# A change to a kernel

A Trainium2 kernel in raw Bass. Each change is traced through the code before it is run; then its result is given, and at the end why.

## The inputs

From the reference program:

~~~python
D_MODEL = 1024
BATCH = 1
SEQ = 512
DEPTH = 2
H_ATTN = 8
D_ATTN = 64
ATTN_QK = H_ATTN * 2 * D_ATTN
ATTN_V = H_ATTN * 2 * D_ATTN
Q_BLOCK = 128
N_BUCKETS = 32
MAX_DISTANCE = 128
H_MLSTM = 4
DK_MLSTM = 128
DV_MLSTM = 256
MLSTM_QK = H_MLSTM * DK_MLSTM
MLSTM_V = H_MLSTM * DV_MLSTM
N_MLSTM_GATES = 4
CONV_WIDTH = 3
MLSTM_CHUNK = 64
D_FF = ((8 * D_MODEL // 3 + 255) // 256) * 256
EPS = 1e-6
SPLIT_SIZES = (ATTN_QK, ATTN_QK, ATTN_V, MLSTM_QK, MLSTM_QK, MLSTM_V, MLSTM_V,
               N_MLSTM_GATES * H_MLSTM, D_MODEL, D_MODEL)
D_IN = 2 * ATTN_QK + ATTN_V + 2 * MLSTM_QK + 2 * MLSTM_V + N_MLSTM_GATES * H_MLSTM + 2 * D_MODEL
kernel_name = 'hybrid_diffattn_mlstm_encoder'
_drawn_inputs = setup_inputs
def setup_inputs(seed: int = 0) -> dict:
    key = jax.random.key(seed)
    ks = jax.random.split(key, 24)
    nrm = jax.random.normal
    D = D_MODEL
    def gain(k, n):
        return 1.0 + 0.05 * nrm(k, (DEPTH, n), jnp.float32)
    ib = 0.1 * nrm(ks[13], (DEPTH, 2, H_MLSTM), jnp.float32)
    fb = jnp.linspace(3.0, 6.0, H_MLSTM, dtype=jnp.float32) + 0.1 * nrm(ks[14], (DEPTH, 2, H_MLSTM), jnp.float32)
    return {
        'x': nrm(ks[0], (BATCH, SEQ, D), jnp.float32),
        'rel_bias': 0.5 * nrm(ks[1], (N_BUCKETS, H_ATTN), jnp.float32),
        'ln_mix_pre': gain(ks[2], D),
        'ln_mix_post': gain(ks[3], D),
        'ln_ffn_pre': gain(ks[4], D),
        'ln_ffn_post': gain(ks[5], D),
        'w_in': nrm(ks[6], (DEPTH, D, D_IN), jnp.float32) * D ** -0.5,
        'lambda_q1': 0.1 * nrm(ks[7], (DEPTH, D_ATTN), jnp.float32),
        'lambda_k1': 0.1 * nrm(ks[8], (DEPTH, D_ATTN), jnp.float32),
        'lambda_q2': 0.1 * nrm(ks[9], (DEPTH, D_ATTN), jnp.float32),
        'lambda_k2': 0.1 * nrm(ks[10], (DEPTH, D_ATTN), jnp.float32),
        'attn_subln': gain(ks[11], 2 * D_ATTN),
        'mlstm_conv': nrm(ks[12], (DEPTH, CONV_WIDTH, 2 * MLSTM_QK), jnp.float32) * CONV_WIDTH ** -0.5,
        'mlstm_gate_bias': jnp.concatenate([ib, fb], axis=1),
        'mlstm_norm': gain(ks[15], MLSTM_V),
        'w_branch_attn': nrm(ks[16], (DEPTH, ATTN_V, D), jnp.float32) * ATTN_V ** -0.5,
        'w_branch_mlstm': nrm(ks[17], (DEPTH, MLSTM_V, D), jnp.float32) * MLSTM_V ** -0.5,
        'w_out': nrm(ks[18], (DEPTH, D, D), jnp.float32) * D ** -0.5,
        'w_gate_up': nrm(ks[19], (DEPTH, D, 2 * D_FF), jnp.float32) * D ** -0.5,
        'w_down': nrm(ks[20], (DEPTH, D_FF, D), jnp.float32) * D_FF ** -0.5,
    }
def setup_inputs(seed=0):
    import zlib
    import numpy as np
    out = dict(_drawn_inputs(seed))
    spreads = {}
    factors = {'lambda_q2': 3.392}
    for name, (base, spread) in spreads.items():
        noise = np.random.default_rng([zlib.crc32(name.encode()), seed]).standard_normal(out[name].shape)
        drawn = base * np.exp(spread * noise) if base else spread * noise
        out[name] = __import__('jax').numpy.asarray(drawn.astype(out[name].dtype))
    for name, factor in factors.items():
        out[name] = (out[name] * factor).astype(out[name].dtype)
    return out
~~~

## The kernel

This version passes the check below. Parts that the changes do not touch are left out, as marked.

~~~python
import math
from contextlib import ExitStack, contextmanager
import concourse.bass as bass
from concourse import mybir
F32 = mybir.dt.float32
F32R = mybir.dt.float32r
ALU = mybir.AluOpType
ACT = mybir.ActivationFunctionType
P = 128
D = 1024
T = 512
KC = D // P
TB = T // P
HA = 8
DA = 64
HM = 4
DK = 128
DV = 256
DFF = 2816
FC = DFF // P
# ... lines 21 to 24 left out
U_GATE = 0
U_ATT = U_GATE + 2
U_MLSTM = U_ATT + 3 * HA
U_MERGE = U_MLSTM + 6 * HM
U_OUT = U_MERGE + 4 * KC
U_FFN = U_OUT + KC
U_DOWN = U_FFN + 2 * FC
UNITS = U_DOWN + 3 * KC
RAW_SLOTS = 4
SPLIT_SLOTS = 2
# ... lines 35 to 42 left out
TOEP_SIZE = (P + 1) * 2 * T
class Count:
    def __init__(self):
        self.base, self.k = 0, 0
    def next(self, n=1):
        self.k += n
        return self.base + self.k
    def now(self):
        return self.base + self.k
# ... lines 52 to 62 left out
def hybrid_encoder(nc, depth, x_in, stream, small_in, rel_in, onehot_in, rows_dram, toep_dram, out):
    ctx = ExitStack()
    with ctx:
        sem = lambda name: ctx.enter_context(nc.semaphore(name))
        free = [nc.sbuf_base + (-nc.sbuf_base) % 64]
        def place(name, shape, dt, at=None):
            n = 4
            for s in shape[1:]:
                n *= s
            n += -n % 64
            off = free[0] if at is None else at
            if at is None:
                free[0] += n
            return nc.alloc_sbuf_tensor_at(name, shape, dt, offset=off), off + n
        def new(name, shape, dt=F32):
            return place(name, shape, dt)[0]
        ident = new("ident", [P, P])
        ones = new("ones", [P, T])
# ... lines 81 to 83 left out
        mask_fw = new("mask_fw", [P, P])
        mask_bw = new("mask_bw", [P, P])
        small_all = new("small_all", [P, depth, SMALL])
        small = new("small", [P, SMALL])
        lam = new("lam", [P, 8])
        raw = [new(f"raw{i}", [P, D]) for i in range(RAW_SLOTS)]
        w_hi = [new(f"w_hi{i}", [P, D], F32R) for i in range(SPLIT_SLOTS)]
        w_lo = [new(f"w_lo{i}", [P, D], F32R) for i in range(SPLIT_SLOTS)]
        x = new("x", [P, KC, T])
        h_at = free[0]
        h_hi = new("h_hi", [P, KC, T], F32R)
        h_lo = new("h_lo", [P, KC, T], F32R)
        y, _ = place("y", [P, KC, T], F32, h_at)
# ... lines 97 to 102 stand in the diff
        m_at = free[0]
        m_hi = new("m_hi", [P, KC, T], F32R)
        m_lo = new("m_lo", [P, KC, T], F32R)
# ... lines 106 to 109 left out
        s_tile = [new(f"s{i}", [P, T]) for i in range(8)]
        q_t = [new(f"q_t{i}", [P, T]) for i in range(2)]
# ... lines 112 to 118 stand in the diff
        for i in range(2):
            t_, at = place(f"v_tok{i}", [P, TB, P], F32, at)
            v_tok.append(t_)
# ... lines 122 to 127 stand in the diff
        at = work_at
        gates = []
# ... lines 130 to 133 left out
        at = work_at
# ... lines 135 to 138 left out
        masked, masked_at = [], at
# ... lines 140 to 142 left out
        qm, at = place("qm", [P, T], F32, at)
        km, at = place("km", [P, T], F32, at)
# ... lines 145 to 148 left out
        vm, at = place("vm", [P, TB, DV + 1], F32, at)
# ... lines 150 to 153 left out
        hm, at = place("hm", [P, TB, DV], F32, at)
        hp, at = place("hp", [P, 8], F32, at)
        hg, at = place("hg", [P, 2, 2, TB], F32, at)
        sel, at = place("sel", [P, 2, P], F32, at)
        dn, at = place("dn", [P, 4, TB], F32, at)
        assert at <= nc.sbuf_usable_end, at
        free[0] = max(free[0], at)
        at = work_at
        g_hi, at = place("g_hi", [P, KC, T], F32R, at)
        g_lo, at = place("g_lo", [P, KC, T], F32R, at)
# ... lines 164 to 169 left out
        f_hi, at = place("f_hi", [P, FC, T], F32R, mix_at)
        f_lo, at = place("f_lo", [P, FC, T], F32R, at)
        sil = []
        for i in range(2):
            t_, at = place(f"sil{i}", [P, T], F32, at)
            sil.append(t_)
        pf, at = place("pf", [P, T], F32, at)
# ... lines 177 to 183 stand in the diff
        oa = ctx.enter_context(nc.psum_tensor("oa", [P, T], F32))
        mi = ctx.enter_context(nc.psum_tensor("mi", [P, T], F32))
        s_raw = [sem(f"raw_full{i}") for i in range(RAW_SLOTS)]
        s_hi = sem("w_hi_done")
        s_split = sem("w_split_done")
        s_unit = [sem(f"unit_done{i}") for i in range(2)]
        s_pj_free = [sem(f"pj_free{i}") for i in range(2)]
        s_sc_free = [sem(f"sc_free{i}") for i in range(2)]
        s_tp_free = [sem(f"tp_free{i}") for i in range(2)]
        s_oa_free = sem("oa_free")
        s_mi_free = sem("mi_free")
# ... lines 195 to 200 stand in the diff
        s_sq = sem("square_ready")
        s_squsd = sem("square_summed")
# ... lines 203 to 205 left out
        s_h = sem("h_chunk_ready")
        s_act = sem("act_chain")
        s_dve = sem("dve_chain")
# ... lines 209 to 220 left out
        s_vtr = sem("v_transposed")
        s_vtok = sem("v_tokens_ready")
        s_sc = sem("scores_done")
        s_max = sem("row_max_ready")
        s_exp = sem("exp_ready")
        s_a = sem("a_ready")
        s_atr = sem("a_transposed")
        s_at = sem("a_t_ready")
        s_pv = sem("pv_done")
        s_sqa = sem("head_square_ready")
        s_ssa = sem("head_square_summed")
        s_ra = sem("head_rinv_ready")
        s_ao = sem("head_output_ready")
        s_hpar = sem("mlstm_head_params_ready")
        s_bc = sem("stabiliser_broadcast")
        s_mask = sem("masked_ready")
        s_dexp = sem("decay_ready")
        s_cv = sem("conv_ready")
        s_qm = sem("silu_ready")
# ... lines 240 to 251 left out
        s_sg = sem("merge_sigmoid_ready")
        s_mg = sem("merged_ready")
# ... lines 254 to 259 stand in the diff
        block = ctx.enter_context(nc.Block())
        @block.sync
# ... lines 262 to 267 stand in the diff
                    sp.dma_start(raw[s][:], stream[bass.ds(i * RAW_SLOTS + s, 1), :, :].rearrange("a p n -> (a p) n")).then_inc(s_raw[s], 16)
        @block.gpsimd
        def _(pool):
            pool.memset(ident[:], 0.0).then_inc(s_pool, 1)
            pool.memset(mask_fw[:], 0.0).then_inc(s_pool, 1)
            pool.memset(mask_bw[:], 0.0).then_inc(s_pool, 1)
            pool.memset(ones[:], 1.0).then_inc(s_const, 1)
# ... lines 275 to 301 left out
        def _(pe):
            pj_use = [Count(), Count()]
            sc_use = [Count(), Count()]
            tp_use = [Count(), Count()]
            oa_use, mi_use = Count(), Count()
# ... lines 307 to 313 stand in the diff
            pe.wait_ge(s_in, 64)
            for i in range(2):
# ... lines 316 to 351 stand in the diff
            def taken(bank):
# ... lines 353 to 382 stand in the diff
                         oa_use: 2, mi_use: 2, hparn: 1, qmn: 1, vmtokn: 2, amn: 1, hnn: 1}
            per_layer = {pj_use[0]: 71, pj_use[1]: 71,
# ... lines 385 to 391 stand in the diff
                pe.wait_ge(s_lam_in, lamn.next())
# ... lines 393 to 401 stand in the diff
                    pe.wait_ge(s_ready, cnt.next())
# ... lines 403 to 429 stand in the diff
                        taken(e)
                        for j in range(TB):
                            mm = pe.transpose(tp[e][:, j * P:(j + 1) * P], vm_t[e][:, j * P:(j + 1) * P], ident[:])
                        mm.then_inc(s_vmtr, 1)
                    pe.wait_ge(s_qm, qmn.next())
                    for jb in range(TB):
                        pe.wait_ge(s_sc_free[jb % 2], sc_use[jb % 2].next())
# ... lines 437 to 453 left out
                    for e in range(2):
                        pe.wait_ge(s_sc_free[e], sc_use[e].next())
                        for tb in range(TB):
                            mm = pe.transpose(sc[e][:, tb * P:(tb + 1) * P], hm[:, tb, e * P:(e + 1) * P], ident[:])
                        mm.then_inc(s_htr, 1)
                mon.next(2 * HM)
                with loop(pe, KC, {pj_use[0]: 2, pj_use[1]: 2}) as i:
                    tile(l, U_MERGE, h_hi, h_lo, i * 4)
                    tile(l, U_MERGE + 1, h_hi, h_lo, i * 4)
                    pe.wait_ge(s_mo, mon.now())
                    tile(l, U_MERGE + 2, a_hi, a_lo, i * 4)
                    tile(l, U_MERGE + 3, m_hi, m_lo, i * 4)
# ... lines 466 to 478 stand in the diff
                pe.wait_ge(s_ff, ffn.next(FC))
                for j in range(KC):
                    pe.wait_ge(s_pj_free[j % 2], pj_use[j % 2].next())
# ... lines 482 to 490 stand in the diff
            def link(ins):
# ... lines 492 to 497 stand in the diff
            act.dma_start(relt[:], rel_in).then_inc(s_in, 16)
            act.dma_start(small_all[:], small_in.rearrange("l p c -> p l c")).then_inc(s_in, 16)
            act.wait_ge(s_const, 7)
            for i in range(2):
# ... lines 502 to 513 stand in the diff
                act.activation(sq[k % 2][:], src, ACT.Square).then_inc(s_sq, 1)
            def rinv_from_mi(width, ready):
                link(act.activation(rinv[:], mi[:], ACT.Ln, scale=1.0 / width, bias=eps[:]))
                act.sem_inc(s_mi_free, 1)
                act.activation(rinv[:], rinv[:], ACT.Exp, scale=-0.5).then_inc(ready, 1)
            def norm_before():
                for k in range(KC):
                    act.wait_ge(s_x, xn.next())
                    square(x[:, k, :], k)
                act.wait_ge(s_squsd, squsd.next(KC))
                rinv_from_mi(D, s_rinv)
                for k in range(KC):
                    act.wait_ge(s_hf, hfn.next())
                    act.activation(h_hi[:, k, :], hf[k % 3][:], ACT.Copy).then_inc(s_hhi, 1)
# ... lines 528 to 535 stand in the diff
                ins = act.activation(dst, pj[u % 2][:], func, scale=scale, bias=bias_ap)
                if done is None:
                    ins.then_inc(s_pj_free[u % 2], 1)
                else:
                    link(ins)
                    act.sem_inc(s_pj_free[u % 2], 1)
                    act.sem_inc(done, 1)
            def load_bias(h, passed, b):
                act.dma_start(bias[b][:], toep_dram[bass.ds(passed + h, 1), P - 1:P - 1 + P * 2 * T].rearrange(
                    "a (p n) -> (a p) n", p=P)[:, 0:TOEP]).then_inc(s_bias[b], 16)
            tpi = [0]
            def from_tp(dst, done, cnt, s_full):
# ... lines 548 to 552 left out
                act.sem_inc(done, 1)
            def qkv(l, h, extra):
                p = h % 2
                u = U_ATT + 3 * h
                evac(l, u, extra, q_t[p][:], scale=DA ** -0.5)
                evac(l, u + 1, extra, k_t[p][:])
                evac(l, u + 2, extra, v_t[:])
            def v_tokens(p):
# ... lines 561 to 567 stand in the diff
                act.wait_ge(s_lam_sum, lamn.next())
                link(act.activation(lam[:, 2:4], mi[:, 0:2], ACT.Exp))
                act.sem_inc(s_mi_free, 1)
                act.sem_inc(s_lam_exp, 1)
# ... lines 572 to 574 left out
                link(act.activation(g_abs[:], g_f[:], ACT.Abs))
                link(act.activation(g_abs[:], g_abs[:], ACT.Exp, scale=-1.0))
# ... lines 577 to 613 stand in the diff
                        act.wait_ge(s_mask, maskn.next())
                        for jb in range(TB):
# ... lines 616 to 619 left out
                            if rest.stop > rest.start:
                                act.activation(tile_[:, rest], tp[d][:, rest], ACT.Exp, bias=b)
                            last = act.activation(tile_[:, me], masked[d][:, jb, :], ACT.Exp, bias=b)
# ... lines 623 to 632 stand in the diff
                        act.wait_ge(s_vmtr, vmtrn.next())
                        link(act.activation(vm[:, :, e * P:(e + 1) * P],
                                            tp[e][:].rearrange("p (b n) -> p b n", b=TB), ACT.Copy))
                        act.sem_inc(s_tp_free[e], 1)
                        act.sem_inc(s_vmtok, 1)
                    evac(l, U_MLSTM + 4, h * 3, sig_o[0][:], func=ACT.Sigmoid)
                    for tb in range(TB):
                        act.wait_ge(s_hm, hmn.next())
                        last = act.activation(sq[tb // 2][:, tb % 2 * DV:(tb % 2 + 1) * DV], hm[:, tb, :], ACT.Square, accum_out=dn[:, 2, tb:tb + 1])
# ... lines 642 to 658 left out
            act.wait_ge(s_x, xn.next(KC))
# ... lines 660 to 662 left out
        def _(dve):
            chain = Count()
            def link(ins):
# ... lines 666 to 672 stand in the diff
                return t_[:, bass.ds(i, 1), :].rearrange("p a t -> p (a t)")
            def norm_before(g):
                dve.wait_ge(s_rinv, rinvn.next())
                def low(k):
                    dve.wait_ge(s_hhi, hhin.next())
                    dve.tensor_tensor(h_lo[:, k, :], hf[k % 3][:], h_hi[:, k, :].bitcast(F32),
                                      ALU.subtract).then_inc(s_h, 1)
                for k in range(KC):
                    if k >= 3:
                        dve.wait_ge(s_h, hn.next())
                    dve.scalar_tensor_tensor(out=hf[k % 3][:], in0=x[:, k, :], scalar=small[:, g + k:g + k + 1],
                                             in1=rinv[:], op0=ALU.mult, op1=ALU.mult).then_inc(s_hf, 1)
# ... lines 685 to 688 left out
            def norm_after(l, last_units, g):
                for j, u in enumerate(last_units):
                    dve.wait_ge(s_unit[u % 2], unit(l, u))
# ... lines 692 to 707 stand in the diff
            with loop(dve, depth, per_layer) as l:
                link(dve.tensor_scalar(small[:], small_all[:, bass.ds(l, 1), :].rearrange("p a c -> p (a c)"),
                                       1.0, None, ALU.mult))
                dve.tensor_tensor(lam[:, 0:2], small[:, C_LQ1:C_LQ1 + 2], small[:, C_LK1:C_LK1 + 2],
                                  ALU.mult).then_inc(s_lam_in, 1)
# ... lines 713 to 728 left out
                dve.tensor_tensor(g_fm[:], cum_f[:], m_run[:], ALU.add).then_inc(s_gfm, 1)
                dve.tensor_scalar(neg_m[:], m_run[:], -1.0, None, ALU.mult).then_inc(s_grel, 1)
# ... lines 731 to 739 stand in the diff
                        dve.memset(junk[:], 0.0)
                        link(dve.tensor_tensor_reduce(out=s_tile[t][:], in0=sc[t % 2][:],
                                                      in1=bias[b][:, T - P - qb * P:2 * T - P - qb * P],
                                                      scale=1.0, scalar=-3e38, op0=ALU.add, op1=ALU.max,
                                                      accum_out=stat[:, 0, t:t + 1]))
# ... lines 745 to 772 stand in the diff
                        for d in range(2):
                            dve.tensor_scalar(hg[:, g, d, :], src[:, :, bass.ds(h + 32 * d, 1)].rearrange("p b a -> p (b a)"),
                                              1.0, None, ALU.mult)
                    dve.memset(vm[:, :, DV:DV + 1], 1.0)
                    for d in range(2):
# ... lines 778 to 787 stand in the diff
                        link(dve.tensor_scalar(cv[:], bank[:], hp[:, 3 * j + 1:3 * j + 2], None, ALU.mult))
                        link(dve.scalar_tensor_tensor(out=cv[:, 1:T], in0=bank[:, 0:T - 1], scalar=hp[:, 3 * j:3 * j + 1],
                                                      in1=cv[:, 1:T], op0=ALU.mult, op1=ALU.add))
                        link(dve.scalar_tensor_tensor(out=cv[:, 0:T - 1], in0=bank[:, 1:T],
                                                      scalar=hp[:, 3 * j + 2:3 * j + 3],
# ... lines 793 to 798 stand in the diff
                        for d in range(2):
                            r = slice(jb * P, T) if d == 0 else slice(0, (jb + 1) * P)
                            t_ = d_tile[4 * d + jb]
                            last = dve.scalar_tensor_tensor(out=t_[:, r], in0=sc[jb % 2][:, r], scalar=DK ** -0.5,
                                                            in1=t_[:, r], op0=ALU.mult, op1=ALU.mult)
                        if jb < TB - 1:
                            last.then_inc(s_sc_free[jb % 2], 1)
# ... lines 806 to 808 left out
                    for tb in range(TB):
                        dve.wait_ge(s_num, numn.next(2))
                        f, b_ = (oa, mi) if tb % 2 == 0 else (tp[0], tp[1])
                        for d, bank in enumerate((f, b_)):
                            last = dve.tensor_scalar(dn[:, d, tb:tb + 1], bank[:, DV:DV + 1], -1.0,
# ... lines 814 to 941 left out
    rows_dram = nc.dram_tensor("rows_scratch", (HA, 2 * T), F32, kind="Internal").ap()
    toep_dram = nc.dram_tensor("toeplitz_scratch", (HA, TOEP_SIZE), F32, kind="Internal").ap()
# ... lines 944 to 947 left out
~~~

## The check

Each version is built for the chip and then run in the instruction-level simulator with its race detector on. The run must end, and the outputs must be finite and agree with the reference within bounds. A version can fail by a data race, a semaphore race, a deadlock, NaN or inf, wrong values, a read of memory that it has not written, or a refusal by the build. The simulator fills memory that was never written with NaN and refuses most reads of bytes that still belong to an earlier tile. The race detector takes semaphore waits and drains, with what follows from them, as order. Queue order serves between TensorE's matmuls and transposes, except in the row-tile case below; on another engine it does not order a compute instruction's write after an earlier compute instruction's read, whatever the distance. It also counts as data races, when nothing orders them, two engines on one PSUM bank and 32-partition quadrant, reads included; two matmuls from different row tiles of one tiling mode into one bank and quadrant; and two Pool instructions in which different Q7 cores both read or both write the same 16 partitions, the cores being counted from each operand's start partition. A wait on an engine's compute instruction covers its earlier compute instructions. Most reads of SBUF or PSUM bytes last written under another tensor's name are refused, padding included.

## Change 1, to the kernel above

~~~diff
--- before.py
+++ after.py
@@ -97,6 +97,7 @@
         sq = [new(f"sq{i}", [P, T]) for i in range(2)]
         hf = [new(f"hf{i}", [P, T]) for i in range(3)]
         rinv = new("rinv", [P, T])
+        acc = hf[2]
         mix_at = free[0]
         a_hi = new("a_hi", [P, KC, T], F32R)
         a_lo = new("a_lo", [P, KC, T], F32R)
@@ -112,7 +113,7 @@
         k_t = [new(f"k_t{i}", [P, T]) for i in range(2)]
         v_t = new("v_t", [P, T])
         sqa = new("sqa", [P, T])
-        stat = new("stat", [P, 4, 8])
+        stat = new("stat", [P, 5, 8])
         junk = new("junk", [P, 1])
         at = m_at
         v_tok, a_t, bias = [], [], []
@@ -122,6 +123,7 @@
         for i in range(TB):
             t_, at = place(f"a_t{i}", [P, T], F32, at)
             a_t.append(t_)
+        rows_at = at
         for i in range(2):
             t_, at = place(f"bias{i}", [P, TOEP], F32, at)
             bias.append(t_)
@@ -177,7 +179,7 @@
         assert at <= nc.sbuf_usable_end, at
         onehot, at = place("onehot", [N_BUCKETS, 2 * T], F32, work_at)
         relt, at = place("relt", [N_BUCKETS, HA], F32, at)
-        rows, at = place("rows", [HA, 2 * T], F32, at)
+        rows, _ = place("rows", [HA, 2 * T], F32, rows_at)
         pj = [ctx.enter_context(nc.psum_tensor(f"pj{i}", [P, T], F32)) for i in range(2)]
         sc = [ctx.enter_context(nc.psum_tensor(f"sc{i}", [P, T], F32)) for i in range(2)]
         tp = [ctx.enter_context(nc.psum_tensor(f"tp{i}", [P, T], F32)) for i in range(2)]
@@ -195,6 +197,7 @@
         s_const = sem("const_done")
         s_in = sem("inputs_in")
         s_rel = sem("rel_rows_done")
+        s_rows = sem("rows_copied")
         s_rowd = sem("rows_in_dram")
         s_toep = sem("toeplitz_in_dram")
         s_x = sem("x_chunk_ready")
@@ -254,6 +257,10 @@
         s_sil = sem("silu_gate_ready")
         s_ff = sem("ffn_chunk_ready")
         s_y = sem("y_ready")
+        s_sqy = sem("output_square_ready")
+        s_sqacc = sem("output_square_added")
+        s_acc = sem("output_squares_ready")
+        s_accsum = sem("output_squares_summed")
         s_out = sem("out_written")
         def unit(l, u, extra=0):
             return l * (UNITS // 2) + (u // 2 + 1) + extra
@@ -262,6 +269,12 @@
         def _(sp):
             for s in range(RAW_SLOTS):
                 sp.dma_start(raw[s][:], stream[s]).then_inc(s_raw[s], 16)
+            sp.wait_ge(s_rows, 1)
+            sp.dma_start(rows_dram, rows[:]).then_inc(s_rowd, 16)
+            sp.wait_ge(s_rowd, 16)
+            for h in range(HA):
+                skew = bass.AP(toep_dram.tensor, h * TOEP_SIZE, [[2 * T + 1, P], [1, 2 * T]])
+                sp.dma_start(skew, rows_dram[h:h + 1, :].to_broadcast([P, 2 * T])).then_inc(s_toep, 16)
             with sp.Fori(1, depth * UNITS // RAW_SLOTS) as i:
                 for s in range(RAW_SLOTS):
                     sp.wait_ge(s_split, i * RAW_SLOTS + (s + 1 - RAW_SLOTS))
@@ -307,7 +320,7 @@
             sqn, hn, vtokn, an, atn, sqan = (Count() for _ in range(6))
             lamn, greln, gemn = Count(), Count(), Count()
             hparn, qmn, vmtokn, amn, hnn = (Count() for _ in range(5))
-            mon, mgn, ffn = Count(), Count(), Count()
+            mon, mgn, ffn, accn = Count(), Count(), Count(), Count()
             for s in [*s_pj_free, *s_sc_free, *s_tp_free, s_oa_free, s_mi_free]:
                 pe.sem_inc(s, 1)
             pe.wait_ge(s_const, 7)
@@ -316,36 +329,49 @@
                 pe.wait_ge(s_sc_free[i], sc_use[i].next())
                 mm = pe.matmul(sc[i][0:HA, :], relt[:], onehot[:, i * T:(i + 1) * T], start=True, stop=True)
                 mm.then_inc(s_rel, 1)
-            def product(l, u, uoff, bank, hi, lo, blocks, k0=0, first=True, last=True, chunk_wait=None):
+            def block_product(bank, b, k, hi, lo, kk, first, last):
+                w = slice(k * P, (k + 1) * P)
+                pe.matmul(pj[bank][:], w_hi[b][:, w], hi[:, kk, :], start=first, stop=False)
+                pe.matmul(pj[bank][:], w_hi[b][:, w], lo[:, kk, :], start=False, stop=False)
+                return pe.matmul(pj[bank][:], w_lo[b][:, w], hi[:, kk, :], start=False, stop=last)
+            def product(l, u, uoff, bank, hi, lo, blocks, k0=0, first=True, last=True, at_chunk=None, chunk0=0):
                 b = u % 2
                 pe.wait_ge(s_split, l * UNITS + uoff + (u + 1))
                 for k in range(blocks):
-                    if chunk_wait is not None:
-                        pe.wait_ge(s_h, chunk_wait.next())
-                    w = slice(k * P, (k + 1) * P)
-                    pe.matmul(pj[bank][:], w_hi[b][:, w], hi[:, k0 + k, :], start=first and k == 0, stop=False)
-                    pe.matmul(pj[bank][:], w_hi[b][:, w], lo[:, k0 + k, :], start=False, stop=False)
-                    mm = pe.matmul(pj[bank][:], w_lo[b][:, w], hi[:, k0 + k, :], start=False,
-                                   stop=last and k == blocks - 1)
+                    for work in (at_chunk or {}).get(chunk0 + k, ()):
+                        work()
+                    mm = block_product(bank, b, k, hi, lo, k0 + k, first and k == 0, last and k == blocks - 1)
                 mm.then_inc(s_unit[b], 1)
-            def tile(l, u, hi, lo, uoff=0, chunk_wait=None):
+            def tile(l, u, hi, lo, uoff=0, at_chunk=None, chunk0=0):
                 pe.wait_ge(s_pj_free[u % 2], pj_use[u % 2].next())
-                product(l, u, uoff, u % 2, hi, lo, KC, chunk_wait=chunk_wait)
-            def sum_square(k, sqn):
+                product(l, u, uoff, u % 2, hi, lo, KC, at_chunk=at_chunk, chunk0=chunk0)
+            def tile_pair(l, u):
+                for d in range(2):
+                    pe.wait_ge(s_pj_free[d], pj_use[d].next())
+                    pe.wait_ge(s_split, l * UNITS + (u + d + 1))
+                for k in range(KC):
+                    pe.wait_ge(s_h, hn.next())
+                    for d in range(2):
+                        mm = block_product(d, d, k, h_hi, h_lo, k, k == 0, k == KC - 1)
+                        if k == KC - 1:
+                            mm.then_inc(s_unit[d], 1)
+            def sum_square(k):
                 if k == 0:
                     pe.wait_ge(s_mi_free, mi_use.next())
                 pe.wait_ge(s_sq, sqn.next())
                 pe.matmul(mi[:], ones[:, 0:P], sq[k % 2][:], start=k == 0, stop=k == KC - 1).then_inc(s_squsd, 1)
-            def proj(l, h, hoff=0):
+            def sum_output():
+                pe.wait_ge(s_acc, accn.next())
+                pe.wait_ge(s_mi_free, mi_use.next())
+                pe.matmul(mi[:], ones[:, 0:P], acc[:], start=True, stop=True).then_inc(s_accsum, 1)
+            def proj(l, h, hoff=0, at_chunk=None):
                 for j in range(3):
-                    tile(l, U_ATT + 3 * h + j, h_hi, h_lo, 3 * hoff)
+                    tile(l, U_ATT + 3 * h + j, h_hi, h_lo, 3 * hoff, at_chunk, j * KC)
             tpi = [0]
-            def transpose4(srcs, done, ready, ready_sem):
+            def transpose4(srcs, done):
                 b = tpi[0] % 2
                 tpi[0] += 1
                 pe.wait_ge(s_tp_free[b], tp_use[b].next())
-                if ready_sem is not None:
-                    pe.wait_ge(ready_sem, ready)
                 for j, src in enumerate(srcs):
                     mm = pe.transpose(tp[b][:, j * P:(j + 1) * P], src, ident[:])
                 mm.then_inc(done, 1)
@@ -353,30 +379,45 @@
                 pe.wait_ge(s_pj_free[bank], pj_use[bank].now() + 1)
             def v_transpose(h):
                 taken(h % 2)
-                transpose4([v_t[:, j * P:(j + 1) * P] for j in range(TB)], s_vtr, None, None)
-            def scores(p):
-                taken(0)
-                taken(1)
-                for t in range(8):
-                    qb, c = t // 2, t % 2
-                    pe.wait_ge(s_sc_free[t % 2], sc_use[t % 2].next())
+                transpose4([v_t[:, j * P:(j + 1) * P] for j in range(TB)], s_vtr)
+            def scores(p, qb):
+                for c in range(2):
+                    pe.wait_ge(s_sc_free[c], sc_use[c].next())
                     r = slice(c * DA, (c + 1) * DA)
-                    pe.matmul(sc[t % 2][:], q_t[p][r, qb * P:(qb + 1) * P], k_t[p][r, :],
+                    pe.matmul(sc[c][:], q_t[p][r, qb * P:(qb + 1) * P], k_t[p][r, :],
                               start=True, stop=True).then_inc(s_sc, 1)
-            def attend(p):
-                for kb in range(TB):
-                    transpose4([s_tile[2 * qb][:, kb * P:(kb + 1) * P] for qb in range(TB)], s_atr,
-                               an.next(TB) if kb == 0 else None, s_a if kb == 0 else None)
-                pe.wait_ge(s_vtok, vtokn.next())
-                pe.wait_ge(s_oa_free, oa_use.next())
-                for kb in range(TB):
-                    pe.wait_ge(s_at, atn.next())
-                    mm = pe.matmul(oa[:], v_tok[p][:, kb, :], a_t[kb][:], start=kb == 0, stop=kb == TB - 1)
-                mm.then_inc(s_pv, 1)
+            def a_transpose(kb):
+                if kb == 0:
+                    pe.wait_ge(s_a, an.next(TB))
+                transpose4([s_tile[2 * qb][:, kb * P:(kb + 1) * P] for qb in range(TB)], s_atr)
+            def values(p, kb):
+                if kb == 0:
+                    pe.wait_ge(s_vtok, vtokn.next())
+                    pe.wait_ge(s_oa_free, oa_use.next())
+                pe.wait_ge(s_at, atn.next())
+                mm = pe.matmul(oa[:], v_tok[p][:, kb, :], a_t[kb][:], start=kb == 0, stop=kb == TB - 1)
+                if kb == TB - 1:
+                    mm.then_inc(s_pv, 1)
             def head_sum():
                 pe.wait_ge(s_sqa, sqan.next())
                 pe.wait_ge(s_mi_free, mi_use.next())
                 pe.matmul(mi[:], ones[:, 0:P], sqa[:], start=True, stop=True).then_inc(s_ssa, 1)
+            def step(l, h, hoff=0, before=True):
+                p = h % 2
+                at = {2: [lambda: v_transpose(h)]}
+                for qb in range(TB):
+                    at.setdefault(8 + 4 * qb, []).append(lambda qb=qb: scores(p, qb))
+                if before:
+                    for kb in range(TB):
+                        at.setdefault(4 + kb, []).append(lambda kb=kb: a_transpose(kb))
+                        at.setdefault(6 + kb, []).append(lambda kb=kb: values(1 - p, kb))
+                    at[14] = [head_sum]
+                if h < HA - 1:
+                    proj(l, h + 1, hoff, at)
+                else:
+                    for c in sorted(at):
+                        for work in at[c]:
+                            work()
             per_pair = {pj_use[0]: 3, pj_use[1]: 3, sc_use[0]: 8, sc_use[1]: 8, tp_use[0]: 5, tp_use[1]: 5,
                         oa_use: 2, mi_use: 2, vtokn: 2, an: 8, atn: 8, sqan: 2}
             per_mlstm = {pj_use[0]: 3, pj_use[1]: 3, sc_use[0]: 3, sc_use[1]: 3, tp_use[0]: 4, tp_use[1]: 4,
@@ -385,7 +426,7 @@
                          sc_use[0]: 32 + 4 * 3 + 1, sc_use[1]: 32 + 4 * 3 + 1,
                          tp_use[0]: 20 + 4 * 4, tp_use[1]: 20 + 4 * 4,
                          oa_use: 8 + 4 * 2, mi_use: 4 + 1 + 8 + 4 * 2,
-                         sqn: 32, hn: 16, vtokn: 8, an: 32, atn: 32, sqan: 8, lamn: 1,
+                         sqn: 16, accn: 2, hn: 16, vtokn: 8, an: 32, atn: 32, sqan: 8, lamn: 1,
                          greln: 1, gemn: 1, hparn: 4, qmn: 4, vmtokn: 8, amn: 4, hnn: 4,
                          mon: 8, mgn: 8, ffn: FC}
             with loop(pe, depth, per_layer) as l:
@@ -393,9 +434,8 @@
                 pe.wait_ge(s_mi_free, mi_use.next())
                 pe.matmul(mi[:, 0:2], ones[:, 0:P], lam[:, 0:2], start=True, stop=True).then_inc(s_lam_sum, 1)
                 for k in range(KC):
-                    sum_square(k, sqn)
-                tile(l, U_GATE, h_hi, h_lo, chunk_wait=hn)
-                tile(l, U_GATE + 1, h_hi, h_lo)
+                    sum_square(k)
+                tile_pair(l, U_GATE)
                 proj(l, 0)
                 for i, (src, s_ready, cnt) in enumerate([(g_rel, s_grel, greln), (g_abs, s_gem, gemn)]):
                     pe.wait_ge(s_sc_free[i], sc_use[i].next())
@@ -403,27 +443,24 @@
                     for j in range(TB):
                         mm = pe.transpose(sc[i][:, j * P:(j + 1) * P], src[:, j * P:(j + 1) * P], ident[:])
                     mm.then_inc(s_gtr, 1)
-                v_transpose(0)
-                def step(h, hoff, more):
-                    p = h % 2
-                    scores(p)
-                    if more:
-                        proj(l, h + 1, hoff)
-                    attend(p)
-                    if more:
-                        v_transpose(h + 1)
-                    head_sum()
+                step(l, 0, before=False)
                 with loop(pe, HA // 2 - 1, per_pair) as i:
-                    step(0, i * 2, True)
-                    step(1, i * 2, True)
-                step(HA - 2, 0, True)
-                step(HA - 1, 0, False)
+                    step(l, 1, i * 2)
+                    step(l, 2, i * 2)
+                step(l, HA - 1)
+                for kb in range(TB):
+                    a_transpose(kb)
+                for kb in range(TB):
+                    values(1, kb)
+                head_sum()
                 with loop(pe, HM, per_mlstm) as h:
+                    for j in range(2):
+                        tile(l, U_MLSTM + j, h_hi, h_lo, h * 6)
                     pe.wait_ge(s_hpar, hparn.next())
                     for d, bank in enumerate(tp):
                         pe.wait_ge(s_tp_free[d], tp_use[d].next())
                         pe.matmul(bank[:], sel[:, d, :], neg_m[:], start=True, stop=True).then_inc(s_bc, 1)
-                    for j in range(4):
+                    for j in range(2, 4):
                         tile(l, U_MLSTM + j, h_hi, h_lo, h * 6)
                     for e in range(2):
                         pe.wait_ge(s_tp_free[e], tp_use[e].next())
@@ -466,13 +503,10 @@
                 pe.wait_ge(s_mg, mgn.next(8))
                 for j in range(KC):
                     tile(l, U_OUT + j, g_hi, g_lo)
-                    if j >= 1:
-                        sum_square(j - 1, sqn)
-                sum_square(KC - 1, sqn)
+                sum_output()
                 for k in range(KC):
-                    sum_square(k, sqn)
-                tile(l, U_FFN, h_hi, h_lo, chunk_wait=hn)
-                tile(l, U_FFN + 1, h_hi, h_lo)
+                    sum_square(k)
+                tile_pair(l, U_FFN)
                 with loop(pe, FC - 1, {pj_use[0]: 1, pj_use[1]: 1}) as i:
                     tile(l, U_FFN + 2, h_hi, h_lo, i * 2)
                     tile(l, U_FFN + 3, h_hi, h_lo, i * 2)
@@ -482,9 +516,7 @@
                     for part, blocks in enumerate((8, 8, FC - 16)):
                         product(l, U_DOWN + 3 * j + part, 0, j % 2, f_hi, f_lo, blocks, 8 * part,
                                 part == 0, part == 2)
-                    if j >= 1:
-                        sum_square(j - 1, sqn)
-                sum_square(KC - 1, sqn)
+                sum_output()
         @block.scalar
         def _(act):
             chain = Count()
@@ -492,6 +524,7 @@
                 ins.then_inc(s_act, 1)
                 act.wait_ge(s_act, chain.next())
             squsd, xn, hfn, lamn, gfmn, vtrn, maxn, atrn, pvn, ssan, aon = (Count() for _ in range(11))
+            sqaccn, accsumn = Count(), Count()
             hparn, bcn, maskn, cvn, vmtrn, hmn, mon, mgn, ffn, yn = (Count() for _ in range(10))
             act.dma_start(x[:], x_in.rearrange("(k p) t -> p k t", p=P)).then_inc(s_in, 16)
             act.dma_start(onehot[:], onehot_in).then_inc(s_in, 16)
@@ -502,12 +535,7 @@
                 act.wait_ge(s_rel, i + 1)
                 link(act.activation(rows[:, i * T:(i + 1) * T], sc[i][0:HA, :], ACT.Copy))
                 act.sem_inc(s_sc_free[i], 1)
-            act.dma_start(rows_dram, rows[:]).then_inc(s_rowd, 16)
-            act.wait_ge(s_rowd, 16)
-            for h in range(HA):
-                skew = bass.AP(toep_dram.tensor, h * TOEP_SIZE, [[2 * T + 1, P], [1, 2 * T]])
-                act.dma_start(skew, rows_dram[h:h + 1, :].to_broadcast([P, 2 * T])).then_inc(s_toep, 16)
-            act.wait_ge(s_toep, 16 * HA)
+            act.sem_inc(s_rows, 1)
             def square(src, k):
                 if k >= 2:
                     act.wait_ge(s_squsd, squsd.now() + (k - 1))
@@ -528,8 +556,11 @@
             def norm_after():
                 for j in range(KC):
                     act.wait_ge(s_y, yn.next())
-                    square(y[:, j, :], j)
-                act.wait_ge(s_squsd, squsd.next(KC))
+                    if j >= 2:
+                        act.wait_ge(s_sqacc, sqaccn.now() + (j - 1))
+                    act.activation(sq[j % 2][:], y[:, j, :], ACT.Square).then_inc(s_sqy, 1)
+                sqaccn.next(KC)
+                act.wait_ge(s_accsum, accsumn.next())
                 rinv_from_mi(D, s_rinv)
             def evac(l, u, extra, dst, done=None, func=ACT.Copy, scale=1.0, bias_ap=0.0):
                 act.wait_ge(s_unit[u % 2], unit(l, u, extra))
@@ -561,7 +592,7 @@
                 from_tp(v_tok[p][:].rearrange("p b n -> p (b n)"), s_vtok, vtrn, s_vtr)
             per_pair = {chain: 2 * (1 + 4 + 1), maxn: 16, vtrn: 2, atrn: 8, pvn: 2, ssan: 2, aon: 2}
             per_mlstm = {chain: 7, hparn: 1, bcn: 2, maskn: 2, cvn: 2, vmtrn: 2, hmn: TB, mon: 2}
-            per_layer = {chain: 84, squsd: 32, xn: 16, hfn: 16, lamn: 1,
+            per_layer = {chain: 84, squsd: 16, sqaccn: 16, accsumn: 2, xn: 16, hfn: 16, lamn: 1,
                          gfmn: 1, vtrn: 8, maxn: 64, atrn: 32, pvn: 8, ssan: 8, aon: 8, hparn: 4, bcn: 8, maskn: 8,
                          cvn: 8, vmtrn: 8, hmn: 4 * TB, mon: 8, mgn: 8, ffn: FC, yn: 16}
             with loop(act, depth, per_layer) as l:
@@ -577,37 +608,60 @@
                 act.activation(g_abs[:], g_abs[:], ACT.Ln, bias=one[:]).then_inc(s_gln, 1)
                 act.wait_ge(s_gfm, gfmn.next())
                 act.activation(g_abs[:], g_fm[:], ACT.Exp, scale=-1.0).then_inc(s_gem, 1)
+                act.wait_ge(s_toep, 16 * HA)
                 load_bias(0, 0, 0)
-                load_bias(1, 0, 1)
                 qkv(l, 0, 0)
-                v_tokens(0)
-                def step(h, passed, more, bias_more):
+                def step(h, pairs=0, before=True):
                     p = h % 2
-                    for t in range(8):
+                    u = U_ATT + 3 * (h + 1)
+                    def exp(t):
                         act.wait_ge(s_max, maxn.next())
                         act.activation(s_tile[t][:], s_tile[t][:], ACT.Exp, bias=stat[:, 1, t:t + 1],
                                        accum_out=stat[:, 2, t:t + 1]).then_inc(s_exp, 1)
-                    if bias_more:
-                        load_bias(h + 2, passed, p)
-                    if more:
-                        qkv(l, h + 1, passed // 2 * 3 if isinstance(passed, int) else pairs[0] * 3)
+                    if h < HA - 1:
+                        load_bias(h + 1, pairs * 2, 1 - p)
+                    v_tokens(p)
+                    if before:
+                        values_in()
+                    if h < HA - 1:
+                        evac(l, u, pairs * 3, q_t[1 - p][:], scale=DA ** -0.5)
+                    if before:
+                        head_square()
+                    for t in range(4):
+                        exp(t)
+                    if before:
+                        head_rinv()
+                    if h < HA - 1:
+                        evac(l, u + 1, pairs * 3, k_t[1 - p][:])
+                    for t in range(4, 8):
+                        exp(t)
+                    if h < HA - 1:
+                        evac(l, u + 2, pairs * 3, v_t[:])
+                    if before:
+                        act.wait_ge(s_ao, aon.next())
+                def values_in():
                     for kb in range(TB):
                         from_tp(a_t[kb][:], s_at, atrn, s_atr)
+                def head_square():
                     act.wait_ge(s_pv, pvn.next())
                     act.activation(sqa[:], oa[:], ACT.Square).then_inc(s_sqa, 1)
-                    if more:
-                        v_tokens(1 - p)
+                def head_rinv():
                     act.wait_ge(s_ssa, ssan.next())
                     rinv_from_mi(2 * DA, s_ra)
-                    act.wait_ge(s_ao, aon.next())
-                pairs = [0]
+                step(0, before=False)
                 with loop(act, HA // 2 - 1, per_pair) as i:
-                    pairs[0] = i
-                    step(0, i * 2, True, True)
-                    step(1, i * 2, True, True)
-                step(HA - 2, 0, True, False)
-                step(HA - 1, 0, False, False)
+                    step(1, i)
+                    step(2, i)
+                step(HA - 1)
+                values_in()
+                head_square()
+                head_rinv()
+                act.wait_ge(s_ao, aon.next())
                 with loop(act, HM, per_mlstm) as h:
+                    for qk in (qm, km):
+                        act.wait_ge(s_cv, cvn.next())
+                        last = act.activation(qk[:], qk[:], ACT.Silu)
+                    last.then_inc(s_qm, 1)
                     act.wait_ge(s_hpar, hparn.next())
                     for d in range(2):
                         act.wait_ge(s_bc, bcn.next())
@@ -623,10 +677,6 @@
                         link(last)
                         act.sem_inc(s_tp_free[d], 1)
                         act.sem_inc(s_dexp, 1)
-                    for qk in (qm, km):
-                        act.wait_ge(s_cv, cvn.next())
-                        last = act.activation(qk[:], qk[:], ACT.Silu)
-                    last.then_inc(s_qm, 1)
                     evac(l, U_MLSTM + 2, h * 3, vm_t[0][:])
                     evac(l, U_MLSTM + 3, h * 3, vm_t[1][:])
                     for e in range(2):
@@ -666,7 +716,7 @@
                 ins.then_inc(s_dve, 1)
                 dve.wait_ge(s_dve, chain.next())
             rinvn, hhin, gln, gtr, scn, expn, ran, lamn, gifn = (Count() for _ in range(9))
-            hn = Count()
+            hn, sqyn, atrn = Count(), Count(), Count()
             biasn = [Count(), Count()]
             bcn, dexpn, stn, numn, rmn, htrn, son, sgn, siln = (Count() for _ in range(9))
             def at(t_, i):
@@ -692,16 +742,23 @@
                     link(dve.tensor_scalar(y[:, j, :], pj[j % 2][:], 1.0, None, ALU.mult))
                     dve.sem_inc(s_pj_free[j % 2], 1)
                     dve.sem_inc(s_y, 1)
+                    dve.wait_ge(s_sqy, sqyn.next())
+                    if j == 0:
+                        link(dve.tensor_scalar(acc[:], sq[0][:], 1.0, None, ALU.mult))
+                    else:
+                        link(dve.tensor_tensor(acc[:], acc[:], sq[j % 2][:], ALU.add))
+                    dve.sem_inc(s_sqacc, 1)
+                dve.sem_inc(s_acc, 1)
                 dve.wait_ge(s_rinv, rinvn.next())
                 for k in range(KC):
                     link(dve.scalar_tensor_tensor(out=hf[k % 2][:], in0=y[:, k, :], scalar=small[:, g + k:g + k + 1],
                                                   in1=rinv[:], op0=ALU.mult, op1=ALU.mult))
                     dve.tensor_tensor(x[:, k, :], x[:, k, :], hf[k % 2][:], ALU.add).then_inc(s_x, 1)
-            per_pair = {chain: 2 * (8 + 2 + 4 + 2), scn: 16, expn: 16, ran: 2, biasn[0]: 16, biasn[1]: 16}
+            per_pair = {chain: 2 * (8 + 3 * 4 + 2), scn: 16, expn: 16, ran: 2, atrn: 8, biasn[0]: 16, biasn[1]: 16}
             per_mlstm = {chain: 3 * 2 + 1 + 5 * 4 + 2 * 2, bcn: 2, dexpn: 2, stn: 4, numn: 8, rmn: 1, htrn: 2, son: 1}
-            per_layer = {chain: 391, rinvn: 4, hhin: 16, gln: 1, gtr: 2, scn: 64, expn: 64, ran: 8, lamn: 1, gifn: 1,
+            per_layer = {chain: 455, rinvn: 4, hhin: 16, gln: 1, gtr: 2, scn: 64, expn: 64, ran: 8, lamn: 1, gifn: 1,
                          biasn[0]: 64, biasn[1]: 64, bcn: 8, dexpn: 8, stn: 16, numn: 32, rmn: 4, htrn: 8,
-                         son: 4, sgn: 16, siln: FC, hn: 16}
+                         son: 4, sgn: 16, siln: FC, hn: 16, sqyn: 16, atrn: 28}
             dve.wait_ge(s_const, 7)
             dve.wait_ge(s_in, 64)
             dve.sem_inc(s_x, KC)
@@ -731,9 +788,29 @@
                 for i, dst in enumerate((gcol, ecol)):
                     dve.wait_ge(s_gtr, gtr.next())
                     dve.tensor_copy(dst[:].rearrange("p b n -> p (b n)"), sc[i][:]).then_inc(s_sc_free[i], 1)
-                def step(h, passed):
+                def combine(qb):
+                    p0, p1 = s_tile[2 * qb], s_tile[2 * qb + 1]
+                    dve.wait_ge(s_exp, expn.next(2))
+                    link(dve.reciprocal(stat[:, 3, 2 * qb:2 * qb + 2], stat[:, 2, 2 * qb:2 * qb + 2]))
+                    link(dve.tensor_scalar(stat[:, 4, qb:qb + 1], stat[:, 3, 2 * qb + 1:2 * qb + 2], lam[:, 5:6],
+                                           None, ALU.mult))
+                    link(dve.tensor_scalar(p1[:], p1[:], stat[:, 4, qb:qb + 1], None, ALU.mult))
+                    dve.scalar_tensor_tensor(out=p0[:], in0=p0[:], scalar=stat[:, 3, 2 * qb:2 * qb + 1],
+                                             in1=p1[:], op0=ALU.mult, op1=ALU.add).then_inc(s_a, 1)
+                def head_output(h):
+                    dve.wait_ge(s_ra, ran.next())
+                    dve.scalar_tensor_tensor(out=at(a_hi, h), in0=oa[:], scalar=lam[:, 6:7], in1=rinv[:],
+                                             op0=ALU.mult, op1=ALU.mult)
+                    link(dve.scalar_tensor_tensor(out=hf[0][:], in0=oa[:], scalar=lam[:, 6:7], in1=rinv[:],
+                                                  op0=ALU.mult, op1=ALU.mult))
+                    dve.sem_inc(s_oa_free, 1)
+                    link(dve.tensor_tensor(at(a_lo, h), hf[0][:], at(a_hi, h).bitcast(F32), ALU.subtract))
+                    dve.sem_inc(s_ao, 1)
+                def step(h, passed=0, before=True):
                     b = h % 2
                     dve.wait_ge(s_bias[b], biasn[b].next(16))
+                    if before:
+                        dve.wait_ge(s_atr, atrn.next(TB))
                     for t in range(8):
                         qb = t // 2
                         dve.wait_ge(s_sc, scn.next())
@@ -745,28 +822,17 @@
                         dve.sem_inc(s_sc_free[t % 2], 1)
                         dve.tensor_scalar(stat[:, 1, t:t + 1], stat[:, 0, t:t + 1], -1.0, None,
                                           ALU.mult).then_inc(s_max, 1)
-                    dve.wait_ge(s_exp, expn.next(8))
-                    link(dve.reciprocal(stat[:, 3, :], stat[:, 2, :]))
-                    link(dve.tensor_scalar(stat[:, 1, 0:TB], stat[:, 3, 1:8:2], lam[:, 5:6], None, ALU.mult))
-                    for qb in range(TB):
-                        p0, p1 = s_tile[2 * qb], s_tile[2 * qb + 1]
-                        link(dve.tensor_scalar(p1[:], p1[:], stat[:, 1, qb:qb + 1], None, ALU.mult))
-                        dve.scalar_tensor_tensor(out=p0[:], in0=p0[:], scalar=stat[:, 3, 2 * qb:2 * qb + 1],
-                                                 in1=p1[:], op0=ALU.mult, op1=ALU.add).then_inc(s_a, 1)
-                    dve.wait_ge(s_ra, ran.next())
-                    dve.scalar_tensor_tensor(out=at(a_hi, passed + h), in0=oa[:], scalar=lam[:, 6:7], in1=rinv[:],
-                                             op0=ALU.mult, op1=ALU.mult)
-                    link(dve.scalar_tensor_tensor(out=hf[0][:], in0=oa[:], scalar=lam[:, 6:7], in1=rinv[:],
-                                                  op0=ALU.mult, op1=ALU.mult))
-                    dve.sem_inc(s_oa_free, 1)
-                    link(dve.tensor_tensor(at(a_lo, passed + h), hf[0][:], at(a_hi, passed + h).bitcast(F32),
-                                           ALU.subtract))
-                    dve.sem_inc(s_ao, 1)
+                        if t % 2 == 1 and t >= 3:
+                            combine(qb - 1)
+                        if t == 3 and before:
+                            head_output(passed + (h - 1))
+                    combine(TB - 1)
+                step(0, before=False)
                 with loop(dve, HA // 2 - 1, per_pair) as i:
-                    step(0, i * 2)
                     step(1, i * 2)
-                step(HA - 2, 0)
-                step(HA - 1, 0)
+                    step(2, i * 2)
+                step(HA - 1)
+                head_output(HA - 1)
                 with loop(dve, HM, per_mlstm) as h:
                     dve.tensor_scalar(hp[:], small[:, bass.ds(h * 8 + C_HEAD, 8)], 1.0, None, ALU.mult)
                     for g, src in enumerate((gcol, ecol)):
@@ -778,10 +844,6 @@
                         last = dve.tensor_scalar(sel[:, d, :], ident[:, bass.ds(h + 32 * d, 1)].to_broadcast([P, P]),
                                                  1.0, None, ALU.mult)
                     last.then_inc(s_hpar, 1)
-                    for d, mask in enumerate((mask_fw, mask_bw)):
-                        dve.wait_ge(s_bc, bcn.next())
-                        dve.tensor_tensor(masked[d][:], tp[d][:].rearrange("p (b n) -> p b n", b=TB),
-                                          mask[:].unsqueeze(1).to_broadcast([P, TB, P]), ALU.add).then_inc(s_mask, 1)
                     for j, cv in enumerate((qm, km)):
                         bank = pj[j]
                         dve.wait_ge(s_unit[j], unit(l, U_MLSTM + j, h * 3))
@@ -793,6 +855,10 @@
                                                       in1=cv[:, 0:T - 1], op0=ALU.mult, op1=ALU.add))
                         dve.sem_inc(s_pj_free[j], 1)
                         dve.sem_inc(s_cv, 1)
+                    for d, mask in enumerate((mask_fw, mask_bw)):
+                        dve.wait_ge(s_bc, bcn.next())
+                        dve.tensor_tensor(masked[d][:], tp[d][:].rearrange("p (b n) -> p b n", b=TB),
+                                          mask[:].unsqueeze(1).to_broadcast([P, TB, P]), ALU.add).then_inc(s_mask, 1)
                     dve.wait_ge(s_dexp, dexpn.next(2))
                     for jb in range(TB):
                         dve.wait_ge(s_st, stn.next())
~~~

### Trace

1. Hunks in order.
 - `acc = hf[2]` names an existing SBUF tensor.
 - `stat` grows from 4 to 5 rows. `rows` moves from `work_at` to `rows_at`, under `bias0`/`bias1`.
 - New semaphores: `s_rows`, `s_sqy`, `s_sqacc`, `s_acc`, `s_accsum`.
 - The row and Toeplitz DMAs move from ACT to SP.
 - PE: `block_product`, `tile_pair` over `pj[0]`/`pj[1]`, work hooked on chunks, `scores` without `taken`, `sum_output`, new attention `step`, mLSTM tiles 0 and 1 ahead of `s_hpar`.
 - ACT: `s_toep` wait moved, `norm_after` through `s_sqy`, new `step`, Silu ahead of the decay work.
 - DVE: `acc` sums, `combine`, `head_output`, a wait on `s_atr`, convolution ahead of `masked`.

2. Space and `rows`. `stat` goes from 128 to 160 bytes, padded to 192, so growth is 64 bytes. `v_tok` takes 4096 bytes and `a_t` 8192, so `rows` covers 12288..16384 of the 32768 bytes at `m_at`, under the bias tiles. Could a bias load overwrite `rows` early? SP waits `s_rowd` 16, then issues eight DMAs to `s_toep`. ACT waits `16 * HA` before `load_bias(0, 0, 0)`, and only the full 128 passes. `act.sem_inc(s_rows, 1)` follows a linked copy. Closed.

3. Output sum of squares. j=0: DVE writes y, increments `s_y`; ACT squares into `sq[0]`; DVE waits `s_sqy` 1, copies to `acc`, increments `s_sqacc` after the link. j=2: ACT waits `s_sqacc >= 1` before rewriting `sq[0]`. j=7 waits 6. Then `s_acc`, PE into `mi`, `s_accsum`, `s_rinv`. The next write of `hf[2]` is in `norm_before`, after `s_rinv`, hence after PE read `acc`. Counts per layer: `sqyn` 16, `sqaccn` 16, `accn` 2, `squsd` 16. `mi_use` keeps 4 for norms. Closed.

4. `tile_pair`. `U_GATE` = 0 and `U_FFN` = 90 are even, so d equals both unit parity and slot. Both slots and both banks are awaited first, and each bank opens one group with `start` at k=0. `s_h` is taken 8 times per pair, 16 per layer. Closed.

5. Does `scores` read `q_t`/`k_t` too early without `taken`? The unit bank is (h+j)%2. In step h the first projection tile waits for bank (h+1)%2, last used by k of head h. At chunk 2 `taken(h % 2)` waits for v's evacuation, later than q and k on ACT, and scores start at chunk 8. In step 7 with no projection, `taken(1)` waits for v of head 7, which covers both. Closed.

6. Step order and deadlock, middle trip. PE chunks: 2 v transpose; 4..7 a transposes of head h-1; 6..9 values; 8, 12, 16, 20 scores; 14 head sum. ACT: v tokens, four `a_t`, q evacuation (tile done at chunk 7), `sqa` (pv at 9), exps 0..3 (scores at 8 and 12), `rinv` (sum at 14), k evacuation (chunk 15), exps 4..7, v evacuation, `s_ao`. DVE at t=3 runs `combine(0)`, then `head_output` on `s_ra`, which ACT reaches without t=4. Chunk 16 needs `sc_free` of t=2,3, already given. No cycle. Transposes number 1 + 3·10 + 5 + 4 = 40, 20 per `tp` bank, in the same order on ACT.

7. Chain counts. DVE `norm_after` adds 16. Each attention step goes from 16 to 8+12+2 = 22 links, so +48 over eight. 391+64 = 455 agrees.

8. `s_atr` on DVE. PE increments it 32 times per layer, but DVE counts `atrn: 28`. In layer 1, step 1 waits for 28+4 = 32, already met by layer 0. Is `s_tile[0]` then overwritten during the transpose of head 0? The write also follows `dve.wait_ge(s_sc, scn.next())`. That score is issued at chunk 8, after the last transpose at chunk 7, and a wait on a compute instruction covers earlier compute instructions of its engine. In step 7 the sorted keys keep that order. The short count is harmless.

9. Bias buffers. In step h ACT loads `bias[1 - p]`, last read by DVE in step h-1. ACT has passed `s_max` for t=7 of that step, which is after the linked reduce. Indices: `step(1, i)` loads head 2i+2 into bias 0, `step(2, i)` head 2i+3 into bias 1. Each semaphore gets 64 per layer. Head outputs go to 2i, 2i+1, then 6 and 7. Closed.

10. mLSTM waits across engines. PE: tiles 0 and 1, `s_hpar`, broadcasts, tiles 2 and 3. DVE: `s_hpar`, convolutions, masks. ACT: Silu, `s_hpar`, decay. No cycle. Writing `qm` waits on a unit queued behind the previous head's PE reads, so that reuse is ordered.

11. The same move, for `hp`. Trip 0 on DVE: `dve.tensor_scalar(hp[:], small[...], ...)` carries no increment and no link. Four `hg` writes, one memset and two `sel` writes follow; the last increments `s_hpar`. Then come `dve.wait_ge(s_unit[j], unit(l, U_MLSTM + j, h * 3))` and `link(dve.tensor_scalar(cv[:], bank[:], hp[:, 3 * j + 1:3 * j + 2], ...))`. Which wait orders the `hp` write before this read? Before the change, DVE waited `s_bc` between them, and PE raised `s_bc` only after `s_hpar`, which covers the `hp` write. Now `s_bc` is waited after the convolution. The remaining wait, `s_unit[0]`, comes from `tile(l, U_MLSTM + 0, ...)`, which PE issues before `pe.wait_ge(s_hpar, ...)`. That tile waits only `s_pj_free` and `s_split`, and neither follows the new `hp`.

12. Is DVE queue order enough? The Trainium skill's VectorE page says the DRAIN does not make a same-engine read-after-write safe, and measures a `[P,1]` scalar operand read stale. It adds that one intervening op removes the stale read, and here seven intervene, so silicon values would probably be right. The check, however, takes semaphore waits and drains as order, and neither stands between the write and the read. The lines from the `hp` write to the read are all printed. The gap recurs in every trip h=0..3. After the first link in trip h, later `hp` reads are covered; the first one is not.

13. Weighing. Steps 2 to 10 close, including the short count of step 8. The fault met first is the read of `hp` in the first convolution of layer 0, whose ordering through `s_bc` the reorder removed. It does not depend on the schedule, only on whether distance on the DVE queue counts as order for a read after a write, which the stated rule does not grant. The forecast is a data race on `hp`. The remaining chance of a pass rests on the seven instructions in between.

Verdict before the run: it fails with a data race (chance of passing: 36 in 100).

### Result

The version failed with a data race.

~~~text
RaceCondition: Single-core race (core 0)
READ(hp_134) without proper synchronization with prior op WRITE(hp_134) which is DVE instruction #440, but this READ is only synchronized with DVE instructions through #439.
Prior Instruction I-4337 : DVE TensorScalarPtr out=[dt.float32@hp_134_set:[[8, 128], [1, 8]]] in=[dt.float32@small_57_set:R[DVE_tmp_4344][[73, 128], [1, 8]], 1] op0=AluOpType.mult reverse0=False op1=AluOpType.bypass reverse1=False apply_transpose=False is_tensor_scalar_addr=False is_scalar_tensor_tensor=False is_tensor_tensor_scan=False negate_second_output=False 
Current Instruction I-4380 : DVE TensorScalarPtr wait:S[unit_done0]>=R[DVE_tmp_4377] out=[dt.float32@qm_126_set:[[512, 128], [1, 512]]] in=[dt.float32@pj0_set:[[512, 128], [1, 512]], dt.float32@hp_134_set+1:[[8, 128], [1, 1]]] op0=AluOpType.mult reverse0=False op1=AluOpType.bypass reverse1=False apply_transpose=False is_tensor_scalar_addr=False is_scalar_tensor_tensor=False is_tensor_tensor_scan=False negate_second_output=False  update:S[dve_chain]++1
~~~

## Trying a fix

Step 11 found this fault. I-4337, DVE instruction #440, is the unlinked write of `hp`; I-4380, the first convolution's `tensor_scalar` into `qm`, reads column 1 of `hp`, waits only on `unit_done0` and is ordered through #439. Linking the write supplies the missing order and keeps the moved lines.

~~~diff
--- before.py
+++ after.py
@@ -756,6 +756,6 @@
                     dve.tensor_tensor(x[:, k, :], x[:, k, :], hf[k % 2][:], ALU.add).then_inc(s_x, 1)
             per_pair = {chain: 2 * (8 + 3 * 4 + 2), scn: 16, expn: 16, ran: 2, atrn: 8, biasn[0]: 16, biasn[1]: 16}
-            per_mlstm = {chain: 3 * 2 + 1 + 5 * 4 + 2 * 2, bcn: 2, dexpn: 2, stn: 4, numn: 8, rmn: 1, htrn: 2, son: 1}
-            per_layer = {chain: 455, rinvn: 4, hhin: 16, gln: 1, gtr: 2, scn: 64, expn: 64, ran: 8, lamn: 1, gifn: 1,
+            per_mlstm = {chain: 3 * 2 + 2 + 5 * 4 + 2 * 2, bcn: 2, dexpn: 2, stn: 4, numn: 8, rmn: 1, htrn: 2, son: 1}
+            per_layer = {chain: 459, rinvn: 4, hhin: 16, gln: 1, gtr: 2, scn: 64, expn: 64, ran: 8, lamn: 1, gifn: 1,
                          biasn[0]: 64, biasn[1]: 64, bcn: 8, dexpn: 8, stn: 16, numn: 32, rmn: 4, htrn: 8,
                          son: 4, sgn: 16, siln: FC, hn: 16, sqyn: 16, atrn: 28}
@@ -835,5 +835,5 @@
                 head_output(HA - 1)
                 with loop(dve, HM, per_mlstm) as h:
-                    dve.tensor_scalar(hp[:], small[:, bass.ds(h * 8 + C_HEAD, 8)], 1.0, None, ALU.mult)
+                    link(dve.tensor_scalar(hp[:], small[:, bass.ds(h * 8 + C_HEAD, 8)], 1.0, None, ALU.mult))
                     for g, src in enumerate((gcol, ecol)):
                         for d in range(2):
~~~

The link makes DVE wait for the `hp` write before anything later in the trip, so the first convolution reads it in order in all four trips. It adds one `chain` count per head, hence 31 to 32 in `per_mlstm` and 455 to 459 in `per_layer`. The wait is on DVE's own write and can close no cycle. The remaining risk is a second race that this one hid, in the tail of the mLSTM or in layer 1. Chance of passing: 82 in 100.

The patched version passed the check.

The pass confirms that the missing order on `hp` was the only fault that the check meets and that the counts 32 and 459 fit; the patched version was not run on a chip. The link cures the fault with real order. It gives up the overlap of the `hp` write with the writes behind it, and keeps all the moved lines. A link on any of the seven DVE writes that follow would cover `hp` too.

## Why change 1 failed

The deciding rule is the check's: semaphore waits and drains, with what follows from them, are order. The result applies it to a read after a write on one engine, where distance on the queue does not serve.

Before the change, the `s_bc` wait stood ahead of the first convolution. PE raised `s_bc` only after its wait on `s_hpar`, whose increment covers the `hp` write.

The Trainium skill's VectorE page calls an unordered same-engine read-after-write unsafe, but measured that one intervening DVE op removes the stale read. Seven intervene here, so likely only the checker objects (not run on a chip).

The trace in hindsight. The forecast was right, and step 11 decided it: the pair it named is the pair in the message, and its count of four `hg` writes, one memset and two `sel` writes recounts to seven. Step 12 says too much where it has no semaphore wait between the write and the read: the wait on `s_unit[0]` of step 11 stands there, but it does not cover the `hp` write. The result settles the doubt of steps 12 and 13: distance on the DVE queue does not count as order for this read after a write. The short count of step 8 (`atrn: 28` against 32 increments) stands unchanged in the patched version, as do the moved `rows` and the new attention order, so none of these trips the check.

To carry over. When a reorder moves a cross-engine wait past a same-engine reader, list the earlier unlinked writes on that engine which the wait covered through the other engine, and check that a remaining wait or drain still covers each one before its first read.
